# A change to a kernel

A Trainium2 kernel in Tile. Each change is traced through the code before it is run; then its result is given, and at the end why.

## The inputs

From the reference program:

~~~python
D_MODEL = 1024
BATCH = 1
SEQ = 512
DEPTH = 2
GRID_W = 64
CTX_LEN = 256
FOUR_GROUPS = 4
FOUR_GC = D_MODEL // 8
FOUR_WIDTH = FOUR_GROUPS * FOUR_GC
NA_HEADS = 8
NA_HEAD_DIM = D_MODEL // 16
NA_WIDTH = NA_HEADS * NA_HEAD_DIM
NA_WIN_ROWS = 8
NA_WIN_COLS = 16
POOL_SIZES = (2, 4, 8, 16)
POOL_GC = D_MODEL // len(POOL_SIZES)
MLP_HIDDEN = 4 * D_MODEL
N_MOD = 6
RMS_EPS = 1e-6
N_EVEN = (DEPTH + 1) // 2
N_ODD = DEPTH // 2
DEPTH_2 = 1
MEM_LEN = 256
HEAD_DIM = 64
NSA_HEADS = D_MODEL // 128
NSA_KV_HEADS = NSA_HEADS // 4
NSA_GROUP = NSA_HEADS // NSA_KV_HEADS
NSA_WIDTH = NSA_HEADS * HEAD_DIM
NSA_KV_WIDTH = NSA_KV_HEADS * HEAD_DIM
CMP_BLOCK = 32
CMP_STRIDE = 16
CMP_HIDDEN = 2 * HEAD_DIM
SLC_BLOCK = 64
N_SELECT = 8
WINDOW = 256
NSA_QBLOCK = SLC_BLOCK
GLA_HEADS = 4
GLA_DK = 64
GLA_DV = 128
GLA_KEY_WIDTH = GLA_HEADS * GLA_DK
GLA_VAL_WIDTH = GLA_HEADS * GLA_DV
GLA_GATE_RANK = 16
GLA_TAU = 16.0
GLA_CHUNK = 64
XATTN_HEADS = 4
XATTN_HEAD_DIM = 128
def setup_inputs(seed=0):
    out = dict(first_inputs(seed))
    for name, value in second_inputs(seed + 1).items():
        if name != "x":
            out[name + "_2"] = value
    return out
def setup_inputs(seed=0):
    import zlib
    import numpy as np
    out = dict(_drawn_inputs(seed))
    spreads = {}
    factors = {'norm1_g': 5.687,
     'q_norm_g': 8.0,
     'k_norm_g': 8.0,
     'rpb': 8.0,
     'ln_mix_g_2': 7.952,
     'nsa_gate_b_2': 8.0,
     'cmp_pos_k_2': 8.0,
     'cmp_w1_k_2': 6.755,
     'cmp_w2_k_2': 6.883,
     'cmp_pos_v_2': 7.015,
     'gla_b_alpha_2': 4.514,
     'gla_norm_g_2': 8.0,
     'ln_x_g_2': 8.0,
     'ln_mem_g_2': 8.0,
     'ln_ffn_g_2': 20.102,
     'conv_b_2': 26.399,
     'ln_final_g_2': 7.958}
    for name, (base, spread) in spreads.items():
        noise = np.random.default_rng([zlib.crc32(name.encode()), seed]).standard_normal(out[name].shape)
        drawn = base * np.exp(spread * noise) if base else spread * noise
        out[name] = __import__('jax').numpy.asarray(drawn.astype(out[name].dtype))
    for name, factor in factors.items():
        out[name] = (out[name] * factor).astype(out[name].dtype)
    return out
~~~

## The kernel

This version passes the check below. Parts that the changes do not touch are left out, as marked.

~~~python
import numpy as np
import concourse.bass as bass
import concourse.bacc as bacc
import concourse.tile as tile
from concourse import mybir
from concourse.bass_utils import run_bass_kernel_spmd
F32 = mybir.dt.float32
F32R = mybir.dt.float32r
I32 = mybir.dt.int32
AF = mybir.ActivationFunctionType
OP = mybir.AluOpType
AX = mybir.AxisListType
P = 128
T = 512
D = 1024
KT = D // P
EPS = 1e-6
MASKED = -1e30
PAGES = 54
# ... lines 20 to 25 stand in the diff
def _chunks(w, width):
    k, n = w.shape
    return np.ascontiguousarray(
        w.reshape(k // P, P, n // width, width).transpose(2, 1, 0, 3)).reshape(n // width, P, -1)
class _Vec:
    def __init__(self):
        self.at, self.n = {}, 0
    def add(self, name, n):
        self.at[name] = (self.n, n)
# ... lines 35 to 45 left out
    half = np.arange(P) // 64
    block = (half[:, None] == half[None, :]) / 64.0
    small = np.concatenate([ident, block], axis=1)
# ... lines 49 to 59 left out
    for j, first, n in ((1, 0, 3), (0, 0, 2), (3, 2, 2)):
# ... lines 61 to 80 left out
    reset = np.ones((P, T), f)
# ... lines 82 to 90 left out
def _layout(x, c, ctx, c_ctx, w_mod, b_mod, norm1_g, norm2_g, w_in_even, w_four, q_norm_g, k_norm_g,
# ... lines 92 to 117 left out
    at = np.cumsum([0, 512, 768, 24, 256, 256, 512, 512, 16, 2048])
    qa, kv, ga, qb, kb, vb, rb, al, mg = [w[:, at[i]:at[i + 1]] for i in range(9)]
    order = [0, 4, 1, 5, 2, 6, 3, 7]
    qa = qa.reshape(D, 8, 64)[:, order].reshape(D, 512)
    kc, vc, ks, vs, kw, vw = [kv[:, i * P:(i + 1) * P] for i in range(6)]
    merge = mg.reshape(D, 2, KT, P).transpose(0, 2, 1, 3).reshape(D, 2048)
    qk = [m[:, i * P:(i + 1) * P] for i in range(2) for m in (qb, kb)]
    a["w_in2"] = _chunks(cat([kc, vc, ks, kw, qa] + qk + [rb, merge], axis=1), 256)
# ... lines 126 to 132 stand in the diff
        a["cmp_w2" + s] = w2[0]
    a["w_alpha2"] = gla_w_alpha2_2[0]
    bn = w_branch_nsa_2[0].reshape(8, 64, D)[order].reshape(512, D)
    a["w_branch"] = _chunks(cat([bn, w_branch_gla_2[0]], axis=0), 256)
    a["w_out2"] = _chunks(w_out_2[0], 256)
    a["w_xq"] = _chunks(w_xq_2[0], 256)
    a["w_xkv"] = _chunks(w_xkv_2[0], 256)
    a["w_xo"] = _chunks(w_xo_2[0], 512)
    up = w_up_2[0].reshape(D, 2, 22, P).transpose(0, 2, 1, 3).reshape(D, 5632)
# ... lines 142 to 161 left out
    put("q_scale", np.concatenate([np.tile(0.125 / slopes[:4], (64, 1)), np.tile(0.125 / slopes[4:], (64, 1))]))
    a["vec"] = vec
    return {n: np.ascontiguousarray(m) for n, m in a.items()}
class Fill:
    def __init__(self, *gens):
        self.gens = list(gens)
    def add(self, *gens):
        self.gens += gens
    def pump(self, cost):
        while cost > 0 and self.gens:
            c = next(self.gens[0], None)
            if c is None:
                self.gens.pop(0)
            else:
                cost -= c
class Kernel:
# ... lines 178 to 182 left out
        self.wpool = pool("weights")
        self.pages = pool("pages")
        self.small = pool("small")
        self.psum = pool("psum", space=bass.MemoryType.PSUM)
        self.dram = pool("dram", space=bass.MemoryType.DRAM)
        self.stop = stop
    def name(self, s):
        self.count += 1
# ... lines 191 to 198 stand in the diff
        return self.psum.tile([P, 512], F32, tag=s, bufs=BANKS[s], name=self.name("ps" + s))
    def tiny(self, n, s=None):
        tag, bufs = (s, 1) if s else ("ty", 40)
        return self.small.tile([P, n], F32, tag=tag, bufs=bufs, name=self.name(s or "ty"))
    def v(self, name, i=0, n=1):
        s = VEC.at[name][0] + i
        return self.vec[:, s:s + n]
    def load(self, src, n):
        raw = self.wpool.tile([P, 2048], F32, tag="raw", bufs=3, name=self.name("raw"))
# ... lines 208 to 213 left out
        hi = self.wpool.tile([P, 2048], F32R, tag="hi", bufs=2, name=self.name("whi"))
# ... lines 215 to 219 left out
    def weights(self, src, k, width):
        n = k * width
        hi, lo = self.split(self.load(src, n), n)
        return tuple(w[:, :n].rearrange("p (k c) -> p k c", k=k) for w in (hi, lo))
    def mm3(self, ps, a, b, first, last):
        mm = self.nc.tensor.matmul
        mm(ps, a[0], b[0], start=first, stop=False)
        mm(ps, a[0], b[1], start=False, stop=False)
        mm(ps, a[1], b[0], start=False, stop=last)
    def dense(self, w, acts, evac, width=256, n0=0, tokens=512, banks="mm", together=False):
        k = len(acts)
        tiles = range(width // P)
        ps = {}
        order = [(n, i) for i in range(k) for n in tiles] if together else [(n, i) for n in tiles for i in range(k)]
        for n, i in order:
            if i == 0:
                ps[n] = self.ps(banks)
            cut = lambda x: x[:, i, n * P:(n + 1) * P]
            self.mm3(ps[n][:, :tokens], (cut(w[0]), cut(w[1])), acts[i], i == 0, i == k - 1)
            if i == k - 1:
                evac(n0 + n, ps[n])
            yield 0.66 * tokens / 512
# ... lines 242 to 254 stand in the diff
        shape = src.shape
        hi = hi if hi is not None else self.page("hi", F32R)[:, :shape[-1]]
        lo = lo if lo is not None else self.page("lo", F32R)[:, :shape[-1]]
        nc.scalar.copy(hi, src)
        nc.vector.tensor_tensor(lo, src, hi.bitcast(F32), OP.subtract)
        return hi, lo
    def rsqrt(self, ps, n, scale):
        nc = self.nc
        x, y, t = self.tiny(n), self.tiny(n), self.tiny(n)
        nc.vector.tensor_scalar(x, ps, scale, EPS, OP.mult, OP.add)
        nc.vector.tensor_scalar(y.bitcast(I32), x.bitcast(I32), -0.5, 1597463007.0, OP.mult, OP.add)
        for s in (1.0, 0.25, 1.0 / 16):
            nc.vector.tensor_tensor(t, y, y, OP.mult)
            nc.vector.scalar_tensor_tensor(t, t, s, x, OP.mult, OP.mult)
            nc.vector.scalar_tensor_tensor(y, t, -3.0, y, OP.add, OP.mult)
        nc.vector.tensor_scalar(y, y, -0.125, None, OP.mult)
        return y
# ... lines 272 to 276 left out
        nc.scalar.activation(y, y, AF.Exp, scale=-0.5)
# ... lines 278 to 296 left out
    def rstd_tokens(self, sums, tokens, tables=False):
        ps = self.ps()
        n = tokens // P
# ... lines 300 to 307 stand in the diff
        return ps
    def norm(self, sums, keep=True, tables=False):
        r = self.rstd_tokens(sums, 512, tables)
        ps = self.spread(r, 512)
        if not keep:
            return r, ps
        row = self.page("row")
# ... lines 315 to 318 left out
        for _ in range(n // 2):
# ... lines 320 to 322 left out
    def modulated(self, h, row, gain, shift, dst=None):
# ... lines 324 to 326 left out
        hi, lo = dst or (self.page("uh", F32R), self.page("ul", F32R))
        nc.scalar.activation(hi, t, AF.Identity, bias=shift)
# ... lines 329 to 332 left out
        hi, lo = self.page("uh", F32R), self.page("ul", F32R)
        nc.scalar.activation(hi, h, AF.Copy, scale=gain)
        nc.vector.scalar_tensor_tensor(lo, h, gain, hi.bitcast(F32), OP.mult, OP.subtract)
        return hi, lo
    def wide_rsqrt(self, ms, n):
        nc = self.nc
        y, t = self.work("wy")[:, :n], self.work("wt")[:, :n]
        nc.scalar.activation(y, ms, AF.Ln, bias=self.eps)
        nc.scalar.activation(y, y, AF.Exp, scale=-0.5)
        nc.scalar.square(t, y)
        nc.vector.scalar_tensor_tensor(t, ms, EPS, t, OP.add, OP.mult)
        nc.vector.scalar_tensor_tensor(y, t, -3.0, y, OP.add, OP.mult)
        return y
# ... lines 346 to 350 left out
        sm = self.const.tile([P, 256], F32, name="ksmall")
        nc.sync.dma_start(sm, self.a["k_small"])
        self.ident, self.block = sm[:, :P], sm[:, P:]
        self.ones = self.const.tile([P, 1], F32, name="ones")
        nc.vector.memset(self.ones, 1.0)
        self.ones_e = self.const.tile([P, P], F32, name="ones_e")
# ... lines 357 to 366 left out
        both = self.v("c", 0, 16)
        nc.scalar.activation(e, both, AF.Exp, scale=-1.0)
# ... lines 369 to 402 left out
        for _ in range(n):
# ... lines 404 to 419 left out
        rows = []
# ... lines 421 to 426 left out
    def mod_direct(self, g):
        nc = self.nc
        rows = [self.ps(), self.ps()]
        for kq in range(4):
            raw = self.load(self.a["w_mod_b"][4 * g + kq], 2048).rearrange("p (k c) -> p k c", k=2)
            for k in range(2):
# ... lines 433 to 438 stand in the diff
        line = self.dram.tile([1024], F32, tag="line", bufs=4, name=self.name("line"))
        for h, ps in enumerate(rows):
            row = self.work("mrow")
            nc.scalar.copy(row[0:1, :], ps[0:1, :])
            nc.gpsimd.dma_start(line[h * 512:(h + 1) * 512].rearrange("(o c) -> o c", o=1), row[0:1, :])
        got = self.tiny(8)
# ... lines 445 to 481 left out
        row, crow = got["row"], got["crow"]
# ... lines 483 to 486 left out
        vals = [self.page("val") for _ in range(4)]
        cvals = [self.page("cval") for _ in range(2)]
        for cc in range(2):
# ... lines 490 to 509 left out
        def first(i):
            self.go(projs[i])
            pairs[i]["pv"] = self.ps("v")
        units = []
# ... lines 514 to 517 left out
        fill = Fill(projs[1], self.some(four, 16), projs[2], self.some(four, 16), projs[3], four)
# ... lines 519 to 525 left out
        def evac(n, ps):
            nc.vector.scalar_tensor_tensor(x[n], ps, self.mv(0, 2, n), x[n], OP.mult, OP.add)
            self.square_into(sums, x[n])
        for cc in range(4):
# ... lines 530 to 533 left out
        for _ in range(n):
# ... lines 535 to 542 left out
        for cc in range(2):
# ... lines 544 to 548 left out
            ps = self.ps("mm")
# ... lines 550 to 556 left out
                ps = self.ps("mm")
# ... lines 558 to 564 left out
            ps = self.ps("mm")
# ... lines 566 to 578 left out
            ms = self.ps("mm")
# ... lines 580 to 589 left out
        for hh in range(2):
# ... lines 591 to 595 left out
            ps = self.ps("mm")
# ... lines 597 to 605 left out
    def transposed(self, parts):
        nc = self.nc
        out = []
        for s in range(0, len(parts), 4):
            some = parts[s:s + 4]
            ps = self.ps("t")
            for e, src in enumerate(some):
                n = src.shape[-1]
                nc.tensor.transpose(ps[:n, e * P:(e + 1) * P], src, self.ident)
            sb = self.work("pt")
            m = sum(src.shape[-1] == P for src in some) * P
            if m:
                nc.scalar.copy(sb[:, :m], ps[:, :m])
            if m < len(some) * P:
                k = some[-1].shape[-1]
                nc.vector.tensor_copy(sb[:k, m:m + P], ps[:k, m:m + P])
            out += [sb[:src.shape[-1], e * P:(e + 1) * P] for e, src in enumerate(some)]
        return out
    def weigh(self, dsts, weights, vals):
        for e in range(max(len(v) for v in vals)):
            for dst, ws, vs in zip(dsts, weights, vals):
                if e < len(vs):
                    self.nc.tensor.matmul(dst, vs[e], ws[e], start=e == 0, stop=e == len(vs) - 1)
    def na_unit(self, i, j, hh, pair, vals, cvals, y, first):
        nc = self.nc
        h = 2 * i + hh
        rows = slice(64 * hh, 64 * hh + 64)
        k0, n = ((0, 2), (0, 3), (1, 3), (2, 2))[j]
        w = n * P
        st = {}
# ... lines 636 to 644 left out
        def soft():
            sw, sc = st["s"]
            pw, pc = self.work("pw"), self.work("pc")
            b = pair["b", hh]
            bias = (b[1][:, :256], b[0][:, :384], b[0][:, :384], b[1][:, 256:])[j]
            m = self.tiny(4)
            nc.vector.tensor_tensor_reduce(pw[:, :w], sw[:, :w], bias, 1.0, -3e38, OP.add, OP.max, m[:, 0:1])
            nc.vector.reduce_max(m[:, 1:2], sc, AX.X)
            nm, r = self.tiny(1), self.tiny(1)
# ... lines 654 to 659 stand in the diff
            nc.vector.tensor_scalar(pc[:, :256], pc[:, :256], r, None, OP.mult)
            st["p"] = [pw[:, e * P:(e + 1) * P] for e in range(n)] + [pc[:, :P], pc[:, P:256]]
        def turn():
            pair["t", j, hh] = self.transposed(st["p"])
        def out():
            pv = pair["pv"]
            vs = [vals[k0 + e] for e in range(n)] + cvals
            self.weigh([pv[64 * k:64 * k + 64, j * P:(j + 1) * P] for k in range(2)],
                       [pair["t", j, k] for k in range(2)],
# ... lines 669 to 679 stand in the diff
        for g in range(4):
            hid = [None] * 8
            def act(n, ps):
                r, q = self.work("relu"), self.work("rsq")
# ... lines 684 to 711 left out
    def layer1_mixer(self, h, sums):
        nc = self.nc
        ip = self.tiny(64, "ip")
# ... lines 715 to 736 stand in the diff
                else:
                    s = m // 2
                    eng.tensor_tensor(nxt[:, first + s:end - s], cur[:, first:end - 2 * s],
# ... lines 740 to 762 stand in the diff
                    cut = lambda t: t[:, 2 * g + k, n * P:(n + 1) * P]
                    self.mm3(ps, (cut(w[0]), cut(w[1])), pooled[2 * g + k], k == 0, k == 1)
# ... lines 765 to 767 left out
        self.dump("hm1", h)
        return sums
    def memory_inputs(self):
# ... lines 771 to 776 left out
        acts = self.halves(KT)
        for i, (hi, lo) in enumerate(acts):
            g = self.v("ln_mem", i)
            nc.scalar.activation(hi, mx[i], AF.Copy, scale=g)
            nc.vector.scalar_tensor_tensor(lo, mx[i], g, hi.bitcast(F32), OP.mult, OP.subtract)
        r = self.rstd_tokens(self.squares(mx), 256, tables=True)
        ps = self.spread(r, 256)
        row = self.page("mrow")
        nc.scalar.copy(row[:, :256], ps[:, :256])
# ... lines 786 to 805 stand in the diff
                             k == 0, k == KT - 1)
                nc.scalar.activation(self.mem_v[j][:, cc * 256:(cc + 1) * 256], ps[:, :256], AF.Copy,
                                     scale=rs[:, j:j + 1])
    def mixer2(self, x, sums):
        nc = self.nc
        xa = [self.gained(x[i], self.v("ln_mix", i)) for i in range(KT)]
# ... lines 812 to 818 stand in the diff
        self.fetch(kb[0], self.a["k_nsa"][:, :512])
        self.fetch(kb[1][:, :439], self.a["k_nsa"][:, 512:951])
        b_slc, b_win, b_cmp = kb[0], kb[1][:, :384], kb[1][:, 384:439]
        feats = {}
        def keep(name):
            def evac(n, ps):
                t = self.page(name)
                nc.vector.tensor_tensor(t, ps, row, OP.mult)
                feats[name, n] = t
            return evac
# ... lines 829 to 855 stand in the diff
        gates = self.tiny(96, "gates")
        for j in range(4):
            g = gates[:, 24 * j:24 * j + 24]
# ... lines 859 to 876 stand in the diff
        o_gla = [self.hilo(t) for t in o_gla]
        mix = [None] * KT
        for cc in range(4):
# ... lines 880 to 893 stand in the diff
                        cut = lambda t: t[:, 4 * b + k, n * P:(n + 1) * P]
                        self.mm3(ps, (cut(wb[0]), cut(wb[1])), acts[k], k == 0, k == 3)
                    nc.vector.scalar_tensor_tensor(ts[b], ts[b], 1.0, ps, OP.add, OP.mult)
                nc.vector.tensor_tensor(ts[0], ts[0], ts[1], OP.add)
                mix[o] = self.hilo(ts[0])
# ... lines 899 to 903 left out
        def evac(n, ps):
            nc.vector.scalar_tensor_tensor(x[n], ps, 0.5, x[n], OP.mult, OP.add)
            self.square_into(sums, x[n])
        for cc in range(4):
# ... lines 908 to 910 left out
    def gelu2(self, x, ps):
        nc = self.nc
        t = self.work("ge")[:ps.shape[0], :ps.shape[1]]
        nc.scalar.copy(x, ps)
        nc.scalar.square(t, ps)
        nc.vector.tensor_scalar(t, t, 0.044715, 1.0, OP.mult, OP.add)
# ... lines 917 to 933 stand in the diff
            ps = self.ps()
            for j in range(16):
# ... lines 936 to 941 stand in the diff
            nc.scalar.copy(g[:, :62], ps[:, :62])
            ps = self.ps()
            dst = self.small.tile([P, 128], F32, tag="cmp" + s, bufs=1, name=self.name("cmp"))
            for hd in range(2):
                gh = g[:, hd * 31:hd * 31 + 31]
                if s == "k":
                    nc.tensor.matmul(ps[hd * 64:hd * 64 + 64, :31], w2[:, :64], gh, start=True, stop=True)
                else:
                    nc.tensor.matmul(ps[:31, hd * 64:hd * 64 + 64], gh, w2[:, :64], start=True, stop=True)
            if s == "k":
                nc.scalar.activation(dst[:, :31], ps[:, :31], AF.Copy, scale=0.5)
# ... lines 953 to 960 stand in the diff
        rows = slice(64 * kv, 64 * kv + 64)
        ns = (j + 1) * P
        nw = min(3, j + 1) * P
# ... lines 964 to 971 stand in the diff
            nc.tensor.matmul(s2[:, :nw], qj, feats["k", 1][rows, k0 * P:k0 * P + nw], start=True, stop=True)
            nc.tensor.matmul(s2[:, 384:415], qj, kcmp[rows, :31], start=True, stop=True)
            st["s"] = s1, s2
        def soft():
            s1, s2 = st["s"]
            p1, p2 = self.work("p1"), self.work("p2")
            b_slc, b_win, b_cmp = biases
            m, e = self.tiny(3), self.tiny(3)
            parts = ((p1[:, :ns], s1[:, :ns], b_slc[:, 512 - ns:]),
                     (p2[:, :nw], s2[:, :nw], b_win[:, 384 - nw:]),
                     (p2[:, 384:415], s2[:, 384:415], b_cmp[:, 24 - 8 * j:55 - 8 * j]))
            for b, (p, s, bias) in enumerate(parts):
                nc.vector.tensor_tensor_reduce(p, s, bias, slope, -1e20, OP.add, OP.max, m[:, b:b + 1])
# ... lines 985 to 990 stand in the diff
            c = self.tiny(3)
            nc.vector.tensor_tensor(c[:, 0:2], e[:, 0:2], gj[:, 1:3], OP.mult)
            nc.vector.tensor_tensor(c[:, 2:3], e[:, 2:3], gj[:, 0:1], OP.mult)
            for b, (p, _, _) in enumerate(parts):
                nc.vector.tensor_scalar(p, p, c[:, b:b + 1], None, OP.mult)
# ... lines 996 to 1014 stand in the diff
        w2 = self.work("wa2")
        self.fetch(w2[:16, :256], self.a["w_alpha2"])
# ... lines 1017 to 1047 stand in the diff
                                OP.subtract)
# ... lines 1049 to 1068 stand in the diff
                nc.tensor.matmul(ps[:, cut], k[rows, cut], q[rows, cut], start=True, stop=True)
            t = self.page("att")
# ... lines 1071 to 1106 stand in the diff
                for c in (2 * m, 2 * m + 1):
# ... lines 1108 to 1125 stand in the diff
        _, row = self.norm(sums)
        o = [None] * 4
        qs = [None] * 4
# ... lines 1129 to 1134 left out
        turns = {}
        units = [self.cross_unit(h, j, qs, o, turns, projs) for h in range(4) for j in range(4)]
# ... lines 1137 to 1139 left out
        def evac(n, ps):
            nc.vector.tensor_tensor(x[n], ps, x[n], OP.add)
            self.square_into(sums, x[n])
        for cc in range(2):
# ... lines 1144 to 1148 left out
        st = {}
# ... lines 1150 to 1177 left out
        xa = [self.gained(x[i], self.v("ln_ffn", i)) for i in range(KT)]
        _, row = self.norm(sums)
        sums, outs = [], []
        for g, (first, n) in enumerate(((0, 8), (8, 8), (16, 6))):
# ... lines 1182 to 1204 left out
            def evac(o, ps):
                nc.vector.tensor_tensor(x[o], ps, x[o], OP.add)
                if g == 2:
                    self.square_into(sums, x[o])
                    t = self.page("out")
                    nc.scalar.activation(t, x[o], AF.Copy, scale=self.v("ln_final", o))
                    outs.append(t)
# ... lines 1212 to 1217 left out
        _, row = self.norm(sums, keep=False)
# ... lines 1219 to 1221 left out
    def dump(self, name, tiles):
        if self.dbg:
            self.dbg(self, name, tiles)
# ... lines 1225 to 1250 left out
~~~

## The check

Each version is built for the chip and then run in the instruction-level simulator with its race detector on. The run must end, and the outputs must be finite and agree with the reference within bounds. A version can fail by a data race, a semaphore race, a deadlock, NaN or inf, wrong values, a read of memory that it has not written, or a refusal by the build. The simulator fills memory that was never written with NaN and refuses most reads of bytes that still belong to an earlier tile. Tile gives a tile its slot at its first write; tiles of one tag take their slots in the order in which the code first writes them, while other ready work may be reordered; a deadlock over slots is found when the kernel is built.

## Change 1, to the kernel above

~~~diff
--- before.py
+++ after.py
@@ -20,6 +20,8 @@
 WIDE = 528
 BANKS = {"mm": 2, "s": 3, "t": 2, "v": 1}
 WORK = 15
+EARLY = 6
+FILL2 = 3.0
 PERM = (np.arange(64)[:, None] + 64 * np.arange(8)[None, :]).reshape(-1)
 def _cols(v):
     return np.ascontiguousarray(v.reshape(-1, P).T)
@@ -126,7 +128,7 @@
     tm = [cat([vs, vw, ga, al, vb[:, :P]], axis=1), vb[:, P:]]
     for i, m in enumerate(tm):
         n = m.shape[1]
-        a[f"w_tm{i}"] = m.reshape(2, 4, P, n).transpose(0, 2, 1, 3).reshape(2, P, 4 * n)
+        a[f"w_tm{i}"] = _chunks(m, n // 2)
     a["gate_b"] = nsa_gate_b_2
     for s, w1, w2 in (("k", cmp_w1_k_2, cmp_w2_k_2), ("v", cmp_w1_v_2, cmp_w2_v_2)):
         a["cmp_w1" + s] = w1[0].reshape(2, 16, 64, P).transpose(0, 2, 1, 3).reshape(P, 2048)
@@ -191,8 +193,9 @@
         return f"{s}_{self.count}"
     def page(self, s, dtype=F32):
         return self.pages.tile([P, WIDE], dtype, tag="pg", bufs=PAGES, name=self.name(s))[:, :512]
-    def wide(self, s, dtype=F32):
-        return self.pages.tile([P, WIDE], dtype, tag="wk", bufs=WORK, name=self.name(s))
+    def wide(self, s, dtype=F32, page=False):
+        tag, bufs = ("pg", PAGES) if page else ("wk", WORK)
+        return self.pages.tile([P, WIDE], dtype, tag=tag, bufs=bufs, name=self.name(s))
     def work(self, s, dtype=F32):
         return self.wide(s, dtype)[:, :512]
     def ps(self, s="s"):
@@ -242,13 +245,14 @@
     def go(self, gen):
         for _ in gen:
             pass
-    def attend(self, units, fill, cost):
+    def attend(self, units, fill, cost, side=iter(())):
         deep = max(len(u) for u in units)
         for t in range(len(units) + deep - 1):
             for s in reversed(range(deep)):
                 u = t - s
                 if 0 <= u < len(units) and s < len(units[u]) and units[u][s]:
                     units[u][s]()
+            next(side, None)
             fill.pump(cost)
     def hilo(self, src, hi=None, lo=None):
         nc = self.nc
@@ -300,8 +304,8 @@
         for j in range(n):
             self.nc.tensor.matmul(ps[:, j:j + 1], sums[0][:, j * P:(j + 1) * P], self.ones, start=True, stop=True)
         return (self.rsqrt_act if tables else self.rsqrt)(ps[:, :n], n, 1.0 / D)
-    def spread(self, r, tokens):
-        ps = self.ps()
+    def spread(self, r, tokens, bank="s"):
+        ps = self.ps(bank)
         for j in range(tokens // P):
             self.nc.tensor.matmul(ps[:, j * P:(j + 1) * P], r[:, j:j + 1].to_broadcast([P, P]), self.ident,
                                   start=True, stop=True)
@@ -433,6 +437,7 @@
                 for h in range(2):
                     nc.tensor.matmul(rows[h][0:1, :], self.silu[:, 2 * kq + k, 0:1], raw[:, k, h * 512:(h + 1) * 512],
                                      start=kq == 0 and k == 0, stop=kq == 3 and k == 1)
+                    yield 0.86
         self.mod_columns(g, rows)
     def mod_columns(self, g, rows):
         nc = self.nc
@@ -654,6 +659,9 @@
             nc.vector.tensor_scalar(nm, m[:, 0:1], m[:, 1:2], -1.0, OP.max, OP.mult)
             nc.scalar.activation(pc[:, :256], sc, AF.Exp, bias=nm, accum_out=m[:, 3:4])
             nc.scalar.activation(pw[:, :w], pw[:, :w], AF.Exp, bias=nm, accum_out=m[:, 2:3])
+            st["e"] = m, r, pw, pc
+        def scale():
+            m, r, pw, pc = st["e"]
             nc.vector.tensor_tensor(r, m[:, 2:3], m[:, 3:4], OP.add)
             nc.vector.reciprocal(r, r)
             nc.vector.tensor_scalar(pw[:, :w], pw[:, :w], r, None, OP.mult)
@@ -669,11 +677,14 @@
                        [[v[:, (2 * i + k) * 64:(2 * i + k + 1) * 64] for v in vs] for k in range(2)])
             if j == 3:
                 y[4 + i] = self.hilo(pv)
-        return [scores, soft, None, turn, out if hh else None]
+        return [scores, soft, scale, turn, out if hh else None]
     def mlp(self, l, h, sums, to_natural=False):
         nc = self.nc
         _, row = self.norm(sums, keep=False, tables=True)
-        self.mod_direct((3, 9)[l])
+        if l == 0:
+            self.go(self.mod_direct(3))
+        else:
+            self.memory_values()
         sums = []
         u = [self.modulated(h[i], row, self.gain(1, l, i), self.mv(l, 3, i)) for i in range(KT)]
         out = h
@@ -715,22 +726,25 @@
         nc.sync.dma_start(ip, self.a["k_pool"])
         ps8 = self.tiny(8, "psg")
         nc.vector.tensor_tensor(ps8, self.v("pool_scale", 0, 8), self.modv[:, 48 + 16:48 + 24], OP.mult)
+        mem = Fill(self.memory_keys(), self.mod_direct(9))
+        mem.pump(0.1)
         _, row = self.norm(sums, keep=False, tables=True)
+        mem.pump(4)
         pooled = [None] * KT
-        for i in (6, 7, 4, 5, 2, 3, 0, 1):
+        edges = self.tiny(16 * KT, "edge")
+        def start(i):
             g = i // 2
             w = (2, 4, 8, 16)[g]
             t = self.work("mt")
             nc.vector.scalar_tensor_tensor(t, h[i], self.gain(0, 1, i), row, OP.mult, OP.mult)
-            up = self.wide("up")
+            up = self.wide("up", page=g >= 2)
             nc.vector.memset(up[:, 0:8], 0.0)
             nc.vector.memset(up[:, 520:528], 0.0)
             nc.scalar.activation(up[:, 8:520], t, AF.Identity, bias=self.mv(1, 0, i))
-            u = up[:, 8:520]
             cur, m = up, 1
-            eng = nc.gpsimd if g == 3 else nc.vector
+            eng = nc.gpsimd if g >= 2 else nc.vector
             while m < w:
-                nxt = self.wide("sm")
+                nxt = self.wide("sm", page=g >= 2)
                 if m == 1:
                     eng.tensor_tensor(nxt[:, 1:528], cur[:, 0:527], cur[:, 1:528], OP.add)
                     first, end = 1, 528
@@ -740,23 +754,34 @@
                                       cur[:, first + 2 * s:end], OP.add)
                     first, end = first + s, end - s
                 cur, m = nxt, 2 * m
-            s = cur[:, 8:520]
+            return i, w, up[:, 8:520], cur[:, 8:520]
+        def end(i, w, u, s):
+            g, k = i // 2, w // 2
             po = self.work("po")
-            nc.vector.scalar_tensor_tensor(po, s, 1.0 / w, u, OP.mult, OP.subtract)
-            k = w // 2
-            edge = self.tiny(16, "edge")
+            done = nc.vector.scalar_tensor_tensor(po, s, 1.0 / w, u, OP.mult, OP.subtract).ins
+            edge = edges[:, 16 * i:16 * i + 16]
             nc.vector.tensor_tensor(edge[:, :k], s[:, :k], ip[:, 16 * g:16 * g + k], OP.mult)
+            if k > 1:
+                nc.vector.tensor_tensor(edge[:, 8:8 + k], s[:, 512 - k:], ip[:, 16 * g + 8:16 * g + 8 + k], OP.mult)
             nc.vector.tensor_tensor(po[:, :k], edge[:, :k], u[:, :k], OP.subtract)
             if k > 1:
-                nc.vector.tensor_tensor(edge[:, 8:8 + k], s[:, 512 - k:], ip[:, 16 * g + 8:16 * g + 8 + k], OP.mult)
                 nc.vector.tensor_tensor(po[:, 512 - k:], edge[:, 8:8 + k], u[:, 512 - k:], OP.subtract)
             if i in (0, 3, 5, 7):
                 self.dump(f"pool{i}", [po])
             pooled[i] = self.hilo(po)
-        self.memory()
+            return done
+        far = [start(i) for i in (6, 7)]
+        near = [start(i) for i in (4, 5)]
+        for i in (2, 3, 0, 1):
+            done = end(*start(i))
+            mem.pump(4)
+        for st in near + far:
+            with self.tc.issue_after(done):
+                done = end(*st)
+        mem.pump(1e9)
         w = self.weights(self.a["w_pool"][0], 8, 256)
         sums = []
-        for g in (2, 1, 0, 3):
+        for g in (1, 0, 2, 3):
             for n in range(2):
                 ps = self.ps()
                 for k in range(2):
@@ -786,20 +811,23 @@
         rs = self.tiny(2, "memr")
         nc.vector.tensor_copy(rs, r)
         self.mem = acts, row, rs
-    def memory(self):
-        nc = self.nc
-        acts, row, rs = self.mem
+    def memory_keys(self):
+        nc = self.nc
+        acts, row, _ = self.mem
         self.mem_k = [self.page("memk"), self.page("memk")]
-        self.mem_v = [self.page("memv"), self.page("memv")]
         def key(n, ps):
             nc.vector.tensor_tensor(self.mem_k[n // 2][:, (n % 2) * 256:(n % 2) * 256 + 256], ps[:, :256],
                                     row[:, :256], OP.mult)
         for cc in range(2):
-            self.go(self.dense(self.weights(self.a["w_xkv"][cc], KT, 256), acts, key, n0=2 * cc, tokens=256))
+            yield from self.dense(self.weights(self.a["w_xkv"][cc], KT, 256), acts, key, n0=2 * cc, tokens=256)
+    def memory_values(self):
+        nc = self.nc
+        acts, _, rs = self.mem
+        self.mem_v = [self.page("memv"), self.page("memv")]
         for cc in range(2):
             w = self.weights(self.a["w_xkv"][2 + cc], KT, 256)
             for j in range(2):
-                ps = self.ps()
+                ps = self.ps("mm")
                 for k in range(KT):
                     cut = lambda t: t[:, j * P:(j + 1) * P]
                     self.mm3(ps[:, :256], (cut(acts[k][0]), cut(acts[k][1])), (w[0][:, k], w[1][:, k]),
@@ -812,7 +840,7 @@
         r, row = self.norm(sums, tables=True)
         kept = self.dram.tile([KT, P, T], F32, name="kept")
         for i in range(KT):
-            nc.gpsimd.dma_start(kept[i], x[i])
+            nc.scalar.dma_start(kept[i], x[i])
         rs = self.tiny(4, "rs4")
         nc.vector.tensor_copy(rs, r)
         kb = [self.page("kb"), self.page("kb")]
@@ -829,27 +857,34 @@
         def w_in2(i):
             return self.weights(self.a["w_in2"][i], KT, 256)
         self.go(self.dense(w_in2(0), xa, keep("c"), together=True))
-        kcmp, vcmp = self.compress(feats["c", 0], feats["c", 1])
+        cmps = []
+        compress = self.compress(feats["c", 0], feats["c", 1], cmps)
+        next(compress)
+        tm = [[self.page("tm") for _ in range(4)] for _ in range(2)]
+        def token_major(half, n, bank):
+            for c in range(2):
+                w = self.weights(self.a[f"w_tm{half}"][c], KT, n)
+                for j in range(4):
+                    ps = self.ps(bank)
+                    for k in range(KT):
+                        cut = lambda t: t[:, j * P:(j + 1) * P]
+                        self.mm3(ps[:, :n], (cut(xa[k][0]), cut(xa[k][1])), (w[0][:, k], w[1][:, k]),
+                                 k == 0, k == KT - 1)
+                        yield 0.25
+                    nc.scalar.activation(tm[half][j][:, c * n:(c + 1) * n], ps[:, :n], AF.Copy, scale=rs[:, j:j + 1])
+        self.go(token_major(0, 212, "s"))
+        decays = self.gla_decays(tm)
+        next(compress)
+        self.go(self.dense(w_in2(1), xa, keep("k")))
+        next(compress)
+        kcmp, vcmp = cmps
         self.dump("kcmp", [kcmp[:, :31]])
-        tm = [[self.page("tm") for _ in range(4)] for _ in range(2)]
-        for half, n in ((0, 424), (1, 384)):
-            ws = [self.weights(self.a[f"w_tm{half}"][s], 4, n) for s in range(2)]
-            for j in range(4):
-                ps = self.ps()
-                for k in range(KT):
-                    w = ws[k // 4]
-                    cut = lambda t: t[:, j * P:(j + 1) * P]
-                    self.mm3(ps[:, :n], (cut(xa[k][0]), cut(xa[k][1])), (w[0][:, k % 4], w[1][:, k % 4]),
-                             k == 0, k == KT - 1)
-                nc.scalar.activation(tm[half][j][:, :n], ps[:, :n], AF.Copy, scale=rs[:, j:j + 1])
-        self.go(self.dense(w_in2(1), xa, keep("k")))
-        qs = []
+        qs = {}
         def keep_q(n, ps):
-            t = self.page("q")
-            nc.vector.scalar_tensor_tensor(t, ps, self.v("q_scale", n), row, OP.mult, OP.mult)
-            qs.append(t)
-        for cc in range(2):
-            self.go(self.dense(w_in2(2 + cc), xa, keep_q, n0=2 * cc))
+            qs[n] = self.page("q")
+            nc.vector.scalar_tensor_tensor(qs[n], ps, self.v("q_scale", n), row, OP.mult, OP.mult)
+        self.go(self.dense(w_in2(2), xa, keep_q))
+        late_q = self.dense(w_in2(3), xa, keep_q, n0=2)
         gb = self.tiny(24, "gb")
         src = self.a["gate_b"]
         nc.sync.dma_start(gb, bass.AP(tensor=src.tensor, offset=src.offset, ap=[[0, P], [1, 24]]))
@@ -859,18 +894,40 @@
             nc.vector.tensor_tensor(g, tm[0][j][:, 256:280], gb, OP.add)
         nc.scalar.activation(gates, gates, AF.Tanh, scale=0.5)
         nc.vector.tensor_scalar(gates, gates, 0.5, 0.5, OP.mult, OP.add)
-        o_nsa = [self.page("on") for _ in range(4)]
-        o_gla = []
-        units = []
-        for j in range(4):
-            turn = {}
-            for i in range(4):
-                for kv in range(2):
-                    units.append(self.nsa_unit(j, i, kv, turn, qs, feats, kcmp, vcmp, tm[0], (b_slc, b_win, b_cmp),
-                                               gates, o_nsa))
-        fill = Fill(self.gla(o_gla, w_in2, xa, row, tm))
-        self.attend(units, fill, 2.0)
+        o_nsa, o_gla = [None] * 4, [None] * 4
+        turns = {}
+        def first(i):
+            if i == 2:
+                self.go(late_q)
+        units = [self.nsa_unit(j, i, kv, turns, qs, feats, kcmp, vcmp, tm[0], (b_slc, b_win, b_cmp), gates, o_nsa,
+                               first)
+                 for i in range(4) for j in range(4) for kv in range(2)]
+        shared = {}
+        def project(what, n):
+            def evac(m, ps):
+                t = self.page("g" + what)
+                nc.vector.tensor_tensor(t, ps, row, OP.mult)
+                if what == "r":
+                    th = self.work("th")
+                    nc.scalar.activation(th, t, AF.Tanh, scale=0.5)
+                    nc.vector.scalar_tensor_tensor(t, th, 1.0, t, OP.add, OP.mult)
+                shared.setdefault((what, n), []).append(t)
+            yield from self.dense(w_in2((4 if what == "qk" else 6) + n), xa, evac)
+        gated = {}
+        def gate(o):
+            def evac(_, ps):
+                t = self.page("gt")
+                nc.vector.tensor_tensor(t, ps, row, OP.mult)
+                nc.scalar.activation(t, t, AF.Tanh, scale=0.5)
+                gated.setdefault(o, []).append(t)
+            yield from self.dense(w_in2(8 + o), xa, evac)
+        fill = Fill(project("qk", 0), token_major(1, 192, "mm"), project("r", 0), late_q, project("qk", 1),
+                    project("r", 1), *[gate(o) for o in range(EARLY)])
+        side = self.gla(o_gla, tm, decays, shared)
+        self.attend(units, fill, FILL2, side)
         fill.pump(1e9)
+        for _ in side:
+            pass
         self.dump("o_nsa", o_nsa)
         self.dump("o_gla", o_gla)
         o_nsa = [self.hilo(t) for t in o_nsa]
@@ -880,14 +937,9 @@
             wb = self.weights(self.a["w_branch"][cc], KT, 256)
             for n in range(2):
                 o = 2 * cc + n
-                ts = []
-                def gate(_, ps):
-                    t = self.work("gt")
-                    nc.vector.tensor_tensor(t, ps, row, OP.mult)
-                    nc.scalar.activation(t, t, AF.Tanh, scale=0.5)
-                    ts.append(t)
-                self.go(self.dense(w_in2(8 + o), xa, gate))
-                us = []
+                if o not in gated:
+                    self.go(gate(o))
+                ts = gated[o]
                 for b, acts in enumerate((o_nsa, o_gla)):
                     ps = self.ps()
                     for k in range(4):
@@ -917,17 +969,22 @@
         nc.vector.tensor_tensor(t, t, x, OP.mult)
         nc.scalar.activation(t, t, AF.Tanh, scale=0.7978845608028654)
         nc.vector.scalar_tensor_tensor(x, t, 1.0, x, OP.add, OP.mult)
-    def compress(self, kc, vc):
-        nc = self.nc
-        res = []
-        for s, src in (("k", kc), ("v", vc)):
-            z = self.wpool.tile([P, 2048], F32, tag="raw", bufs=3, name=self.name("z"))[:, :992]
+    def compress(self, kc, vc, res):
+        nc = self.nc
+        names = "kv"
+        zs, w1s, w2s, gs = [], [], [], []
+        both = self.wpool.tile([P, 2048], F32, tag="raw", bufs=3, name=self.name("z"))
+        for at, s, src in zip((0, 992), names, (kc, vc)):
+            z = both[:, at:at + 992]
             for hd in range(2):
                 rows = slice(hd * 64, hd * 64 + 64)
                 nc.gpsimd.dma_start(z[0:64, hd * 496:hd * 496 + 496], src[rows, :496])
                 nc.gpsimd.dma_start(z[64:128, hd * 496:hd * 496 + 496], src[rows, 16:512])
             z = z.rearrange("p (n j) -> p n j", j=16)
-            nc.vector.tensor_tensor(z, z, self.v("pos_" + s, 0, 16)[:, None, :].to_broadcast([P, 62, 16]), OP.add)
+            nc.gpsimd.tensor_tensor(z, z, self.v("pos_" + s, 0, 16)[:, None, :].to_broadcast([P, 62, 16]), OP.add)
+            zs.append(z)
+        yield
+        for s, z in zip(names, zs):
             w1 = self.load(self.a["cmp_w1" + s], 2048).rearrange("p (j m) -> p j m", j=16)
             w2 = self.work("cw2")
             self.fetch(w2[:, :64], self.a["cmp_w2" + s])
@@ -936,6 +993,10 @@
                 nc.tensor.matmul(ps[:62, :P], z[:, :, j], w1[:, j], start=j == 0, stop=j == 15)
             g = self.work("cg")
             self.gelu2(g[:62, :P], ps[:62, :P])
+            gs.append(g)
+            w2s.append(w2)
+        yield
+        for s, w2, g in zip(names, w2s, gs):
             ps = self.ps()
             nc.tensor.transpose(ps[:, :62], g[:62, :P], self.ident[:62, :62])
             g = self.work("cgt")
@@ -953,8 +1014,8 @@
             else:
                 nc.scalar.activation(dst[:31, :], ps[:31, :128], AF.Copy, scale=0.5)
             res.append(dst)
-        return res
-    def nsa_unit(self, j, i, kv, turns, qs, feats, kcmp, vcmp, tm, biases, gates, o_nsa):
+        yield
+    def nsa_unit(self, j, i, kv, turns, qs, feats, kcmp, vcmp, tm, biases, gates, o_nsa, first):
         nc = self.nc
         h = 4 * kv + i
         slope = 2.0 ** -(h + 1)
@@ -964,8 +1025,9 @@
         k0 = j + 1 - nw // P
         st = {}
         def scores():
-            if i == 0 and kv == 0:
-                turns["pv"] = self.ps("v")
+            if j == 0 and kv == 0:
+                first(i)
+                turns["pv", i] = self.ps("v")
             qj = qs[i][rows, j * P:(j + 1) * P]
             s1, s2 = self.ps("s"), self.ps("s")
             nc.tensor.matmul(s1[:, :ns], qj, feats["k", 0][rows, :ns], start=True, stop=True)
@@ -985,6 +1047,9 @@
             nc.vector.tensor_scalar(m, m, -1.0, None, OP.mult)
             for b, (p, _, _) in enumerate(parts):
                 nc.scalar.activation(p, p, AF.Exp, bias=m[:, b:b + 1], accum_out=e[:, b:b + 1])
+            st["e"] = parts, e, p1, p2
+        def scale():
+            parts, e, p1, p2 = st["e"]
             nc.vector.tensor_scalar(e, e, 1e-30, None, OP.max)
             nc.vector.reciprocal(e, e)
             gj = gates[:, 24 * j + 3 * h:24 * j + 3 * h + 3]
@@ -996,19 +1061,19 @@
             st["p"] = ([p1[:, k * P:(k + 1) * P] for k in range(j + 1)]
                        + [p2[:, k * P:(k + 1) * P] for k in range(nw // P)] + [p2[:, 384:415]])
         def turn():
-            turns[i, kv] = self.transposed(st["p"])
+            turns[j, kv] = self.transposed(st["p"])
         def out():
-            pv = turns["pv"]
+            pv = turns["pv", i]
             vals = [[tm[k][:, g * 64:g * 64 + 64] for k in range(j + 1)]
                     + [tm[k0 + k][:, P + g * 64:P + g * 64 + 64] for k in range(nw // P)]
                     + [vcmp[:31, g * 64:g * 64 + 64]] for g in range(2)]
-            self.weigh([pv[64 * g:64 * g + 64, i * P:(i + 1) * P] for g in range(2)],
-                       [turns[i, g] for g in range(2)], vals)
-            if i == 3:
-                for t in range(4):
-                    nc.scalar.copy(o_nsa[t][:, j * P:(j + 1) * P], pv[:, t * P:(t + 1) * P])
-        return [scores, soft, None, turn, out if kv else None]
-    def gla(self, out, w_in2, xa, row, tm):
+            self.weigh([pv[64 * g:64 * g + 64, j * P:(j + 1) * P] for g in range(2)],
+                       [turns[j, g] for g in range(2)], vals)
+            if j == 3:
+                o_nsa[i] = self.page("on")
+                nc.scalar.copy(o_nsa[i], pv)
+        return [scores, soft, scale, turn, out if kv else None]
+    def gla_decays(self, tm):
         nc = self.nc
         reset = self.page("kg")
         self.fetch(reset, self.a["k_gla"][:, P:])
@@ -1017,31 +1082,32 @@
         ps = self.ps()
         for j in range(4):
             nc.tensor.transpose(ps[:16, j * P:(j + 1) * P], tm[0][j][:, 280:296], self.ident)
-        al = self.page("al")
+        al = self.work("al")
         nc.scalar.copy(al[:16, :], ps[:16, :])
+        out = []
         for n in range(2):
-            yield from self.gla_pair(out, n, w_in2, xa, row, tm, reset, w2, al)
-    def gla_pair(self, out, n, w_in2, xa, row, tm, reset, w2, al):
+            ps = self.ps()
+            nc.tensor.matmul(ps, w2[:16, n * P:(n + 1) * P], al[:16, :], start=True, stop=True)
+            z, e, b = self.work("gz"), self.work("ge"), self.page("gb")
+            nc.scalar.activation(z, ps, AF.Identity, bias=self.v("b_alpha", n))
+            nc.scalar.activation(e, z, AF.Abs)
+            nc.scalar.activation(e, e, AF.Exp, scale=-1.0)
+            nc.scalar.activation(e, e, AF.Ln, bias=self.ones)
+            nc.vector.scalar_tensor_tensor(z, z, 0.0, e, OP.min, OP.subtract)
+            nc.vector.tensor_tensor_scan(b, reset, z, 0.0, OP.mult, OP.add)
+            out.append(b)
+        return out
+    def gla(self, out, tm, decays, shared):
+        for n in range(2):
+            while len(shared.get(("qk", n), ())) < 2:
+                yield
+            yield from self.gla_pair(out, n, tm, decays[n], shared)
+    def gla_pair(self, out, n, tm, b, shared):
         nc = self.nc
         def val(m, h, rows=slice(0, P)):
             return tm[0][m][rows, 296:424] if h == 0 else tm[1][m][rows, (h - 1) * P:h * P]
-        qk = []
-        def keep(_, ps):
-            t = self.page("gqk")
-            nc.vector.tensor_tensor(t, ps, row, OP.mult)
-            qk.append(t)
-        yield from self.dense(w_in2(4 + n), xa, keep)
-        q, k = qk
-        ps = self.ps()
-        nc.tensor.matmul(ps, w2[:16, n * P:(n + 1) * P], al[:16, :], start=True, stop=True)
-        z, e = self.work("gz"), self.work("ge")
-        nc.scalar.activation(z, ps, AF.Identity, bias=self.v("b_alpha", n))
-        nc.scalar.activation(e, z, AF.Abs)
-        nc.scalar.activation(e, e, AF.Exp, scale=-1.0)
-        nc.scalar.activation(e, e, AF.Ln, bias=self.ones)
-        nc.vector.scalar_tensor_tensor(z, z, 0.0, e, OP.min, OP.subtract)
-        b = self.work("gb")
-        nc.vector.tensor_tensor_scan(b, reset, z, 0.0, OP.mult, OP.add)
+        q, k = shared["qk", n]
+        z, e = self.page("gz"), self.page("ge")
         b3 = b.rearrange("p (c t) -> p c t", t=64)
         last = b3[:, :, 63:64]
         nc.vector.tensor_tensor(z.rearrange("p (c t) -> p c t", t=64), last.to_broadcast([P, 8, 64]), b3,
@@ -1049,20 +1115,22 @@
         decay = self.tiny(8, "dec")
         nc.scalar.activation(decay, b3[:, :, 63], AF.Exp, scale=1.0 / 16)
         nc.scalar.activation(z, z, AF.Exp, scale=1.0 / 16)
-        nc.vector.tensor_tensor(z, k, z, OP.mult)
         nc.scalar.activation(e, b, AF.Exp, scale=-1.0 / 16)
         nc.scalar.activation(b, b, AF.Exp, scale=1.0 / 16)
+        yield
+        nc.vector.tensor_tensor(z, k, z, OP.mult)
         nc.vector.tensor_tensor(k, k, e, OP.mult)
         nc.vector.scalar_tensor_tensor(q, q, 0.125, b, OP.mult, OP.mult)
-        ps = self.ps()
+        yield
+        ps = self.ps("mm")
         for m in range(4):
             nc.tensor.transpose(ps[:, m * P:(m + 1) * P], z[:, m * P:(m + 1) * P], self.ident)
         ktok = self.page("ktok")
         nc.scalar.copy(ktok, ps)
-        yield 1.3
+        yield
         att = []
         for hh in range(2):
-            ps = self.ps()
+            ps = self.ps("mm")
             rows = slice(64 * hh, 64 * hh + 64)
             for m in range(4):
                 cut = slice(m * P, (m + 1) * P)
@@ -1071,36 +1139,33 @@
             nc.vector.tensor_tensor(t.rearrange("p (b i) -> p b i", b=4), ps.rearrange("p (b i) -> p b i", b=4),
                                     self.glamask[:, None, :].to_broadcast([P, 4, P]), OP.mult)
             att.append(t)
-            yield 0.9
+            yield
+        while len(shared.get(("r", n), ())) < 2:
+            yield
         st = [self.page("st"), self.page("st")]
         def state(c):
             return st[c // 4][:, (c % 4) * P:(c % 4 + 1) * P]
-        incs = [self.ps(), self.ps()]
-        def inc(c):
-            return incs[c % 2][:, (c // 2) * P:(c // 2 + 1) * P]
-        for c in range(7):
-            m, rows = c // 2, slice(64 * (c % 2), 64 * (c % 2) + 64)
-            for hh in range(2):
-                nc.tensor.matmul(inc(c)[64 * hh:64 * hh + 64], ktok[rows, m * P + 64 * hh:m * P + 64 * hh + 64],
-                                 val(m, 2 * n + hh, rows), start=True, stop=True)
-                yield 0.22
-        for c in range(7):
-            if c == 0:
-                nc.vector.tensor_copy(state(c), inc(c))
-            else:
-                nc.vector.scalar_tensor_tensor(state(c), state(c - 1), decay[:, c:c + 1], inc(c), OP.mult, OP.add)
-        srs = []
-        def keep_r(_, ps):
-            t, th = self.page("r"), self.work("th")
-            nc.vector.tensor_tensor(t, ps, row, OP.mult)
-            nc.scalar.activation(th, t, AF.Tanh, scale=0.5)
-            nc.vector.scalar_tensor_tensor(t, th, 1.0, t, OP.add, OP.mult)
-            srs.append(t)
-        yield from self.dense(w_in2(6 + n), xa, keep_r)
+        for odd in range(2):
+            ps = self.ps("mm")
+            inc = lambda c: ps[:, (c // 2) * P:(c // 2 + 1) * P]
+            for c in range(odd, 7, 2):
+                m, rows = c // 2, slice(64 * odd, 64 * odd + 64)
+                for hh in range(2):
+                    nc.tensor.matmul(inc(c)[64 * hh:64 * hh + 64], ktok[rows, m * P + 64 * hh:m * P + 64 * hh + 64],
+                                     val(m, 2 * n + hh, rows), start=True, stop=True)
+            if not odd:
+                for t in range(2):
+                    nc.scalar.copy(st[t].rearrange("p (m o i) -> p m o i", o=2, i=P)[:, :, 0],
+                                   ps[:, t * 2 * P:(t + 1) * 2 * P].rearrange("p (m i) -> p m i", i=P))
+                yield
+        for c in range(1, 7):
+            nc.vector.scalar_tensor_tensor(state(c), state(c - 1), decay[:, c:c + 1], inc(c) if c % 2 else state(c),
+                                           OP.mult, OP.add)
+        yield
         for hh in range(2):
             h = 2 * n + hh
             rows = slice(64 * hh, 64 * hh + 64)
-            ps = self.ps()
+            ps = self.ps("mm")
             for m in range(4):
                 a = att[hh][:, m * P:(m + 1) * P]
                 nc.tensor.matmul(ps[:, m * P:(m + 1) * P], val(m, h), a, start=True, stop=False)
@@ -1108,18 +1173,21 @@
                     if c:
                         nc.tensor.matmul(ps[:, c * 64:(c + 1) * 64], state(c - 1)[rows],
                                          q[rows, c * 64:(c + 1) * 64], start=False, stop=c % 2 == 1)
-                yield 1.0
             o, sq = self.page("go"), self.work("gsq")
             nc.scalar.copy(o, ps)
-            nc.scalar.square(sq, o)
-            ms = self.ps()
-            nc.tensor.matmul(ms, self.ones_e, sq, start=True, stop=True)
-            rr = self.wide_rsqrt(ms, 512)
-            nc.vector.tensor_scalar(o, o, self.v("gla_g"), -0.25, OP.mult, OP.mult)
-            nc.vector.tensor_tensor(o, o, rr, OP.mult)
-            nc.vector.tensor_tensor(o, o, srs[hh], OP.mult)
-            out.append(o)
-            yield 0.9
+            nc.scalar.square(sq, ps)
+            yield
+            ps = self.ps("mm")
+            for j in range(4):
+                nc.tensor.matmul(ps[:, j:j + 1], sq[:, j * P:(j + 1) * P], self.ones, start=True, stop=True)
+            r = self.rsqrt(ps[:, :4], 4, 1.0 / P)
+            sr = shared["r", n][hh]
+            nc.vector.scalar_tensor_tensor(o, o, 0.5, sr, OP.mult, OP.mult)
+            yield
+            ps = self.spread(r, 512, "mm")
+            nc.vector.scalar_tensor_tensor(o, o, self.v("gla_g"), ps, OP.mult, OP.mult)
+            out[h] = o
+            yield
     def cross(self, x, sums):
         nc = self.nc
         xa = [self.gained(x[i], self.v("ln_x", i)) for i in range(KT)]
~~~

### Trace

1. Hunks in order.
 - Constants `EARLY`, `FILL2`.
 - `w_tm*` packed by `_chunks`, columns split in two.
 - `wide(page=)` can draw on tag `pg` (54 slots).
 - `attend` advances a `side` generator once per step.
 - `spread` takes a bank tag.
 - `mod_direct` becomes a generator.
 - `na_unit` and `nsa_unit` fill their `None` stage with `scale`.
 - `mlp` calls `memory_values` for l=1.
 - `layer1_mixer`: groups 2 and 3 go to GpSimd, `issue_after`, one `edges` tile, `mem` filler.
 - `memory` is split into keys and values.
 - `mixer2`: staged `compress`, `token_major`, early gates, units ordered by i, `gla` as `side`.
 - `kept` is stored from the scalar queue.

2. Weight packing. `_chunks(m, n // 2)` with n=424 gives [2, 128, 8*212]; n=384 gives [2, 128, 8*192]. `self.weights(..., KT, n)` reads k*width = 1696 or 1536, within 2048, and splits it as (k c). The evacuation writes `tm[half][j][:, c * n:(c + 1) * n]`, columns 0:212 then 212:424. Readers use 256:280, 280:296 and 296:424, the old column meaning.

3. Could a bare `yield` (None) end a filler early? `pump` pops on None, but the bare yields that the change adds belong to `gla` and `compress`; `attend` drives the first with `next(side, None)`, plain `next` drives the second. Every generator in `Fill` yields numbers. Both `mod_direct` calls shown are now consumed, by `go` or by `mem`.

4. `layer1_mixer` PSUM. `row` holds one `s` bank (keep=False), and `mod_direct(9)` holds two: three of three. Does anything else take `s` while they are open? `memory_keys` uses `mm`, while `start` and `end` take none. Its costs: 32 steps of 0.33 = 10.6, so `rows` opens after the norm (only one step was pumped before it). `mem.pump(1e9)` finishes `mod_columns` before the w_pool `self.ps()`. No block.

5. Pool arithmetic. Inside `start`, `end` is a local, so the nested function `end` is not disturbed. GpSimd adds SBUF fp32 only, which is legal. `nxt` column 0 is unwritten and `first` grows from 1, as before. `edges[:, 16 * i:16 * i + 16]` gives each i its own slice; the right-edge part is written and read only when k > 1. `issue_after(done)` points to an earlier Vector instruction, so its edges run forward. Pages: h 8, memory halves about 8, row 1, keys 2, held sums 8, pooled 16, about 43.

6. `compress`. One raw tile holds both z, 0:992 and 992:1984. It occupies one of three `raw` slots while `token_major(0)` cycles the other two. Stage 2 reads z, and stage 3 uses saved `w2s`, `gs` (four work slots). `gla_decays` between adds wa2, al, gz, ge: under 15. The third `next(compress)` appends both results before `kcmp, vcmp = cmps`.

7. Name and order in units. i runs 0..3, eight units each. `turns["pv", i]` is created at t=8i and first written at t=8i+5, after the old pv's copy at t=8(i-1)+11=8i+3; `v` with one bank suffices. `turns[j, kv]` is rewritten eight units later, after its `out`. `qs[2]` is needed at t=16.

8. Filler by hand: 3.0 per step is five dense steps (0.66) or twelve of 0.25.
 - qk0 ends at t3, token_major(1) at t8, r0 at t11.
 - late_q ends at t14, qk1 at t17, r1 at t21; gates then advance five steps a turn.
 - `first(2)` at t16 finds late_q spent.
 - `val` reads tm[1] only after the wait on `shared.get(("r", n)...)`, and r0 follows token_major(1) in the list. Written before read.

9. Side: pair 0 runs t4..t8, waits, resumes t12..t19; pair 1 t20..t32. Can `mm` with two banks lock? Each side step allocates one bank and evacuates it before its next `yield`, including the odd bank, consumed by the `range(1, 7)` loop in the same step. A filler tile may stay open across two side steps, which leaves one bank recycling through the free pool.

10. Does `page` exceed 54 in code order? x leaves after `kept`.
 - Base: xa 16, row 1, kb 2, memory 4 = 23.
 - t13: tm 8, b 2, k 2, q 3 or 4, o_nsa 1, q 1, ktok 1, att 2, st 2, r 2: about 48.
 - t30: tm 8, k 2, q 1, o_nsa 3, gates 5, o_gla 4, st 2, att 1, q 1, r 1: 51.
 - Merge: xa 16, row 1, memory 4, split outputs 16, gates 12 = 49, constant as mix takes over; at o=6 two new gates and a split reach 52.
 - At o=7 the second gate's page comes after xa's last matmul.
 
 The printed code stays below 54; pages held by left-out lines cannot be counted here. The old merge loop peaked at about 51, so few can hide.

11. Work slots in `attend`: p1 and p2 of about three units (6), transposed copies 4 to 6, gsq 1, th 1. Near 13 or 14 at worst, and each release precedes the need in code order. `scale` fills the old empty stage, so p1 and p2 live no longer.

12. State recurrence. The even pass writes all four 128-column blocks; the scalar copy's `[:, :, 0]` puts chunks 0,2 in st[0] and 4,6 in st[1] at state(c)'s place. `inc` binds `ps` late and so means the odd bank, used for c=1,3,5 only. c=2: state(1)*decay + state(2) in place. c=6 is last; state(7) is neither written nor read.

13. Normalisation. Sums of sq by `self.ones` times 1/P plus EPS, then `rsqrt`; three rounds give (-2)^3 and -0.125 restores the sign. Old factor: -0.25 times -2 = 0.5; new: 0.5. The last operation has one PSUM input. `rsqrt` and the spread both use `mm`. `ones_e`'s value is in left-out lines; a mean over 128 fits.

14. PSUM groups. `weigh` alternates partitions 0:64 and 64:128. The Trainium skill's PSUM page says the start flag clears bits per bank and quadrant, so these do not disturb one another, and each j's groups end before the next begin.

15. Forecast: no fault was found. The riskiest new access is `val` on tm[1] beside its filler, closed by the wait on r. The tightest resource is the page tag, at 52 counted of 54, where hidden pages would make a slot deadlock. The version should pass.

Verdict before the run: it passes the check (chance of passing: 83 in 100).

### Result

The version passed the check.

## Why change 1 passed

A near version deadlocked:

~~~text
DeadlockException: Deadlock detected!
Tile dec_1968_10408 (needed by I-10409, InstActivation from kernel.py::1113) is waiting for a slot of tag 'dec' of pool 'small' (bufs=1); all of that tag's slots are held by dec_1749_9321.
Tile whi_1923_10203 (needed by I-10205, InstTensorCopy from kernel.py::220) is waiting for a slot of tag 'hi' of pool 'weights' (bufs=2); all of that tag's slots are held by whi_1834_9769, whi_1885_10017.
Tile psmm_1851_9829 (needed by I-9832, InstMatmult from kernel.py::1151) is waiting for a slot of tag 'mm' of pool 'psum' (bufs=2); all of that tag's slots are held by psmm_1836_9775, psmm_1850_9828.
[cut]
~~~

From that version to this one (the hunks that bear on the fault; 8 others are left out):

~~~diff
--- before.py
+++ after.py
@@ -1143,17 +1146,20 @@
         def state(c):
             return st[c // 4][:, (c % 4) * P:(c % 4 + 1) * P]
-        incs = [self.ps("mm"), self.ps("mm")]
-        def inc(c):
-            return incs[c % 2][:, (c // 2) * P:(c // 2 + 1) * P]
-        for c in range(7):
-            m, rows = c // 2, slice(64 * (c % 2), 64 * (c % 2) + 64)
-            for hh in range(2):
-                nc.tensor.matmul(inc(c)[64 * hh:64 * hh + 64], ktok[rows, m * P + 64 * hh:m * P + 64 * hh + 64],
-                                 val(m, 2 * n + hh, rows), start=True, stop=True)
-        for c in range(7):
-            if c == 0:
-                nc.vector.tensor_copy(state(c), inc(c))
-            else:
-                nc.vector.scalar_tensor_tensor(state(c), state(c - 1), decay[:, c:c + 1], inc(c), OP.mult, OP.add)
+        for odd in range(2):
+            ps = self.ps("mm")
+            inc = lambda c: ps[:, (c // 2) * P:(c // 2 + 1) * P]
+            for c in range(odd, 7, 2):
+                m, rows = c // 2, slice(64 * odd, 64 * odd + 64)
+                for hh in range(2):
+                    nc.tensor.matmul(inc(c)[64 * hh:64 * hh + 64], ktok[rows, m * P + 64 * hh:m * P + 64 * hh + 64],
+                                     val(m, 2 * n + hh, rows), start=True, stop=True)
+            if not odd:
+                for t in range(2):
+                    nc.scalar.copy(st[t].rearrange("p (m o i) -> p m o i", o=2, i=P)[:, :, 0],
+                                   ps[:, t * 2 * P:(t + 1) * 2 * P].rearrange("p (m i) -> p m i", i=P))
+                yield
+        for c in range(1, 7):
+            nc.vector.scalar_tensor_tensor(state(c), state(c - 1), decay[:, c:c + 1], inc(c) if c % 2 else state(c),
+                                           OP.mult, OP.add)
         yield
         for hh in range(2):
~~~

The place most likely to break was the two-bank `mm` tag, shared by the fillers and the `gla` side steps. The near version's message names it: `psmm_1851_9829`, needed by the matmul I-9832, waits while `psmm_1836_9775` and `psmm_1850_9828` hold both slots. The consecutive names fit `incs = [self.ps("mm"), self.ps("mm")]`. `psmm_1836` comes two names after `whi_1834`, so it is likely a filler's first accumulator, open across side steps.

There the recurrence ran from `inc(0)` to `inc(6)` alternately through both banks. Bank 1850 could not be released until `inc(1)` in 1851 had been read. Page `st[1]` was first written at c=4, behind the same chain. Why 1836 stayed open is not printed; likely its evacuation wanted a page, and pages are first written in code order, after `st[1]`.

Now `for odd in range(2)` opens one bank at a time. `nc.scalar.copy(st[t]...)` empties the even bank and first-writes both `st` pages from it alone. The odd bank then needs only one slot, beside an open filler. The waits for `dec` and `hi` are likely downstream.

The deciding rule, slots granted at first write and in code order within a tag, is a rule of the builder; the message shows the waits and the holders, but not why 1836 stayed open. The near version produced no program.

On a chip. No chip run of this version is shown, and a pass in the simulator leaves that open.

The trace in hindsight. The forecast was right. Step 9 decided it: one side bank at a time, beside a filler tile that may stay open. It left out that both `st` pages are now first written from the even bank.

Step 10 overcounts t13. "b 2" is 1, since pair 0's decay is last read at t5. "q 3 or 4" is at most 2, since `qs[0]` is last read at t7. The total is 45, not "about 48". Its t30 sum is 50, not 51, since the fourth `o_gla` page is first written only after the matmuls that last read `st`, `att` and q; its merge peak of 52 recounts correctly.

Step 5's "about 43" is also too high. It adds the held sums and the pooled pages at their separate maxima, but in code order each held pair is last read just before its own split is written. Together the two need 16 pages, not 24, so the total is about 35.

Step 6's "gla_decays between adds" is false: it runs before stage 2, when `w2s` and `gs` hold no slots.

The work bound in step 11 is an estimate; steps 10 and 13 lean on left-out lines. The pass settles the page doubt for the build.

To carry over. When side work and fillers share a two-slot PSUM tag, check whether the side chain needs two slots at once while a filler accumulator is open, and whether any page that the chain writes first stands ahead of that filler's evacuation in code order.
